# A change to a kernel

A Trainium2 kernel in Tile for eight cores. Each change is traced through the code before it is run; then its result is given, and at the end why.

## The reference

~~~python
import functools
import jax, jax.numpy as jnp
from jax import lax
import numpy as np
D_MODEL = 1024
BATCH = 1
SEQ = 256
DEPTH = 2
N_MIXERS = 2
N_SUB = 3
EPS = 1e-6
HG_KDIM = 128
HG_HEADS = D_MODEL // HG_KDIM
HG_VDIM = D_MODEL // HG_HEADS
HG_F = HG_HEADS * HG_KDIM
HG_CHUNK = 64
GM_FFN = 6 * D_MODEL
GM_HALF = GM_FFN // 2
GM_GROUPS = 8
GM_GDIM = GM_HALF // GM_GROUPS
GM_CHUNK = 128
D_FF = ((8 * D_MODEL // 3 + 127) // 128) * 128
N_HGRN = (DEPTH + 1) // 2
N_GMLP = DEPTH // 2
kernel_name = "hybrid_hgrn2_gmlp_macaron_adaln"
def rms_norm(h, g):
    hf = h.astype(jnp.float32)
    y = hf * lax.rsqrt(jnp.mean(hf * hf, axis=-1, keepdims=True) + EPS)
    return (y * g.astype(jnp.float32)).astype(h.dtype)
def layer_norm(h, g, b):
    hf = h.astype(jnp.float32)
    mu = jnp.mean(hf, axis=-1, keepdims=True)
    d = hf - mu
    y = d * lax.rsqrt(jnp.mean(d * d, axis=-1, keepdims=True) + EPS)
    return (y * g.astype(jnp.float32) + b.astype(jnp.float32)).astype(h.dtype)
def swiglu(h, w_in, w_out):
    a, b = jnp.split(h @ w_in, 2, axis=-1)
    return (jax.nn.silu(a) * b) @ w_out
def hgrn2_mix(h, w_in, w_out, out_norm, lb):
    B, S, _ = h.shape
    f32 = jnp.float32
    proj = h @ w_in
    q, f, i, g = jnp.split(proj, [HG_F, 2 * HG_F, 2 * HG_F + D_MODEL], axis=-1)
    q = jax.nn.silu(q.astype(f32))
    fx = f.astype(f32)
    log_f = jnp.logaddexp(jnp.log(lb), jnp.log1p(-lb) + jax.nn.log_sigmoid(fx))
    k = (1.0 - lb) * jax.nn.sigmoid(-fx)
    nc = S // HG_CHUNK
    def to_chunks(t, d):
        return t.reshape(B, nc, HG_CHUNK, HG_HEADS, d).transpose(1, 0, 3, 2, 4)
    qc = to_chunks(q, HG_KDIM)
    kc = to_chunks(k, HG_KDIM)
    vc = to_chunks(i.astype(f32), HG_VDIM)
    bc = jnp.cumsum(to_chunks(log_f, HG_KDIM), axis=3)
    causal = jnp.tril(jnp.ones((HG_CHUNK, HG_CHUNK), bool))[:, :, None]
    def step(state, inp):
        qb, kb, vb, bb = inp
        o_inter = jnp.einsum('bhtk,bhkv->bhtv', qb * jnp.exp(bb), state)
        diff = bb[:, :, :, None, :] - bb[:, :, None, :, :]
        decay = jnp.exp(jnp.where(causal, diff, -jnp.inf))
        scores = jnp.einsum('bhtk,bhtsk,bhsk->bhts', qb, decay, kb)
        o_intra = jnp.einsum('bhts,bhsv->bhtv', scores, vb)
        b_last = bb[:, :, -1:, :]
        k_dec = kb * jnp.exp(b_last - bb)
        new_state = state * jnp.exp(b_last[:, :, 0, :, None]) + jnp.einsum('bhsk,bhsv->bhkv', k_dec, vb)
        return new_state, o_inter + o_intra
    state0 = jnp.zeros((B, HG_HEADS, HG_KDIM, HG_VDIM), f32)
    _, o = lax.scan(step, state0, (qc, kc, vc, bc))
    o = o.transpose(1, 0, 3, 2, 4).reshape(B, S, HG_HEADS, HG_VDIM)
    gate = jax.nn.silu(g.astype(f32)).reshape(B, S, HG_HEADS, HG_VDIM)
    o = rms_norm(o, out_norm) * gate
    return o.reshape(B, S, D_MODEL).astype(h.dtype) @ w_out
def gmlp_mix(h, w_in, b_in, ln_g, ln_b, w_s, b_s, w_out):
    B, S, _ = h.shape
    z = jax.nn.gelu(h @ w_in + b_in)
    u, v = jnp.split(z, 2, axis=-1)
    v = layer_norm(v, ln_g, ln_b)
    nc = S // GM_CHUNK
    vc = v.reshape(B, nc, GM_CHUNK, GM_GROUPS, GM_GDIM)
    ws = w_s * jnp.tril(jnp.ones((GM_CHUNK, GM_CHUNK), w_s.dtype))[None]
    vm = jnp.einsum('gts,bnsgc->bntgc', ws, vc) + b_s.T[None, None, :, :, None]
    return (u * vm.reshape(B, S, GM_HALF)) @ w_out
def sublayer(x, fn, pre_g, post_g, shift, scale, gate, res_w):
    h = rms_norm(x, pre_g) * (1.0 + scale) + shift
    return x + res_w * gate * rms_norm(fn(h), post_g)
def setup_float32(seed: int = 0) -> dict:
    key = jax.random.key(0)
    ks = jax.random.split(key, 24)
    f32 = jnp.float32
    def nrm(k, shape, s):
        return s * jax.random.normal(k, shape, f32)
    return {
        "x": nrm(ks[0], (BATCH, SEQ, D_MODEL), 1.0),
        "c": nrm(ks[1], (BATCH, D_MODEL), 1.0),
        "ada_w": nrm(ks[2], (DEPTH, D_MODEL, 3 * N_SUB * D_MODEL), 0.5 * D_MODEL ** -0.5),
        "ada_b": nrm(ks[3], (DEPTH, 3 * N_SUB * D_MODEL), 0.02),
        "norm_pre": 1.0 + nrm(ks[4], (DEPTH, N_SUB, D_MODEL), 0.02),
        "norm_post": 1.0 + nrm(ks[5], (DEPTH, N_SUB, D_MODEL), 0.02),
        "ffn_w_in": nrm(ks[6], (DEPTH, 2, D_MODEL, 2 * D_FF), D_MODEL ** -0.5),
        "ffn_w_out": nrm(ks[7], (DEPTH, 2, D_FF, D_MODEL), D_FF ** -0.5),
        "hg_w_in": nrm(ks[8], (N_HGRN, D_MODEL, 2 * HG_F + 2 * D_MODEL), D_MODEL ** -0.5),
        "hg_w_out": nrm(ks[9], (N_HGRN, D_MODEL, D_MODEL), D_MODEL ** -0.5),
        "hg_out_norm": 1.0 + nrm(ks[10], (N_HGRN, HG_VDIM), 0.02),
        "hg_lb": nrm(ks[11], (DEPTH + 1, HG_F), 0.1),
        "gm_w_in": nrm(ks[12], (N_GMLP, D_MODEL, GM_FFN), D_MODEL ** -0.5),
        "gm_b_in": nrm(ks[13], (N_GMLP, GM_FFN), 0.02),
        "gm_ln_g": 1.0 + nrm(ks[14], (N_GMLP, GM_HALF), 0.02),
        "gm_ln_b": nrm(ks[15], (N_GMLP, GM_HALF), 0.02),
        "gm_w_s": nrm(ks[16], (N_GMLP, GM_GROUPS, GM_CHUNK, GM_CHUNK), GM_CHUNK ** -0.5),
        "gm_b_s": 1.0 + nrm(ks[17], (N_GMLP, GM_GROUPS, GM_CHUNK), 0.02),
        "gm_w_out": nrm(ks[18], (N_GMLP, GM_HALF, D_MODEL), GM_HALF ** -0.5),
    }
def reference_float32(x, c, ada_w, ada_b, norm_pre, norm_post, ffn_w_in, ffn_w_out,
              hg_w_in, hg_w_out, hg_out_norm, hg_lb,
              gm_w_in, gm_b_in, gm_ln_g, gm_ln_b, gm_w_s, gm_b_s, gm_w_out):
    B = x.shape[0]
    lb_all = jnp.cumsum(jax.nn.softmax(hg_lb.astype(jnp.float32), axis=0), axis=0)
    cond = jax.nn.silu(c)
    for i in range(DEPTH):
        mod = (cond @ ada_w[i] + ada_b[i]).reshape(B, 3 * N_SUB, D_MODEL)[:, :, None, :]
        j = i // N_MIXERS
        if i % N_MIXERS == 0:
            mixer = functools.partial(hgrn2_mix, w_in=hg_w_in[j], w_out=hg_w_out[j],
                                      out_norm=hg_out_norm[j], lb=lb_all[i])
        else:
            mixer = functools.partial(gmlp_mix, w_in=gm_w_in[j], b_in=gm_b_in[j], ln_g=gm_ln_g[j],
                                      ln_b=gm_ln_b[j], w_s=gm_w_s[j], b_s=gm_b_s[j], w_out=gm_w_out[j])
        fns = (functools.partial(swiglu, w_in=ffn_w_in[i, 0], w_out=ffn_w_out[i, 0]),
               mixer,
               functools.partial(swiglu, w_in=ffn_w_in[i, 1], w_out=ffn_w_out[i, 1]))
        res_ws = (0.5, 1.0, 0.5)
        for s in range(N_SUB):
            x = sublayer(x, fns[s], norm_pre[i, s], norm_post[i, s],
                         mod[:, 3 * s], mod[:, 3 * s + 1], mod[:, 3 * s + 2], res_ws[s])
    return x
_drawn_inputs = setup_float32
def setup_float32(seed=0):
    import zlib
    import numpy as np
    out = dict(_drawn_inputs(seed))
    spreads = {}
    factors = {'norm_pre': 4.254,
     'norm_post': 5.616,
     'hg_out_norm': 7.929,
     'hg_lb': 8.0,
     'gm_b_in': 8.0,
     'gm_ln_g': 8.0,
     'gm_ln_b': 8.0,
     'gm_b_s': 8.0}
    for name, (base, spread) in spreads.items():
        noise = np.random.default_rng([zlib.crc32(name.encode()), seed]).standard_normal(out[name].shape)
        drawn = base * np.exp(spread * noise) if base else spread * noise
        out[name] = __import__('jax').numpy.asarray(drawn.astype(out[name].dtype))
    for name, factor in factors.items():
        out[name] = (out[name] * factor).astype(out[name].dtype)
    return out
def setup_inputs():
    return {k: jnp.asarray(v).astype(jnp.bfloat16) for k, v in setup_float32(0).items()}
def reference(**inputs):
    out = reference_float32(**{k: v.astype(jnp.float32) for k, v in inputs.items()})
    return jax.tree.map(lambda v: v.astype(jnp.bfloat16), out)
~~~

## The kernel

This version passes the check below. Parts that the changes do not touch are left out, as marked.

~~~python
import ml_dtypes
import numpy as np
import concourse.bass as bass
from concourse import mybir
BF = mybir.dt.bfloat16
F32 = mybir.dt.float32
I32 = mybir.dt.int32
ACTF = mybir.ActivationFunctionType
OP = mybir.AluOpType
AX = mybir.AxisListType
ALL = ("core_a", "core_b", "hbm")
EPS = 1e-6
RSQRT_MAGIC = float(0x5F3759DF)
NCH = 8
FF = 352
KT = (128, 128, 96)
GC = 384
# ... lines 18 to 20 left out
def input_shard_spec():
    return {
# ... lines 23 to 27 left out
        "gm_ln_g": (None, ALL),
        "gm_ln_b": (None, ALL),
        "gm_w_s": (None, ALL, None, None),
        "gm_b_s": (None, ALL, None),
        "gm_w_out": (None, ALL, None),
    }
def _tables():
# ... lines 35 to 38 left out
    M = np.zeros((n, 8, n), np.float32)
    for l in range(7):
# ... lines 41 to 45 left out
        M[:, l] = same & right & (s < mid)
    G[:, 7] = s > t
    G[:, 8] = s <= t
    M[:, 7] = s == t
    ident = np.eye(n, dtype=np.float32)
    tri = (s <= t).astype(np.float32)
    stat = (t // 8 == s // 8) / 1024.0
    tab = np.concatenate([ident, tri, stat, G.reshape(n, -1), M.reshape(n, -1)], axis=1)
    return tab.astype(ml_dtypes.bfloat16)
def kernel(tc, ins, outs):
    nc = tc.nc
    x, out = ins["x"], outs[0]
    pid = nc.sync.partition_id()
    tab_d = nc.inline_tensor(_tables(), name="tables")
    E = mybir.EngineType
    pe, act, dve, pool, sp = nc.tensor, nc.scalar, nc.vector, nc.gpsimd, nc.sync
    with (
        tc.sbuf_pool(name="cst", bufs=1) as cp,
        tc.sbuf_pool(name="wts", bufs=1) as wp,
        tc.sbuf_pool(name="xch", bufs=1) as xp,
        tc.sbuf_pool(name="wk", bufs=2) as wk,
        tc.psum_pool(name="ps", bufs=1) as pp,
    ):
# ... lines 69 to 78 stand in the diff
        ):
            sems = list(cc.sems)
            last = [None]
            def mm(*a, **k):
                last[0] = pe.matmul(*a, **k)
            def tr(*a, **k):
                last[0] = pe.transpose(*a, **k)
            def send(dst, src, **pat):
                sem = sems.pop()
# ... lines 88 to 99 stand in the diff
                src = ins["ada_w"][i // 3, :, (i % 3) * 3072:(i % 3 + 1) * 3072]
                if eng is not None:
                    eng.dma_start(out=ada[i][:], in_=src)
# ... lines 103 to 116 stand in the diff
            adab = [cp.tile([72, 128], BF, name=f"adab{l}") for l in range(2)]
            sp.dma_start(out=adab[0][:], in_=ins["ada_b"][0].rearrange("(c d) -> c d", d=128))
            lbn = cp.tile([128, 3, 128], BF, name="lbn")
            sp.dma_start(out=lbn[:], in_=ins["hg_lb"].rearrange("(o a) b -> o a b", o=1).broadcast_to([128, 3, 128]))
            w_in = {}
            w_out = {}
            def load_ffn(i):
                l, j = i // 2, i % 2
                wi = wp.tile([128, NCH, 2, FF], BF, name=f"wi{i}", tag="wi", bufs=2)
                for k in range(NCH):
                    bulk(wi[:, k], ins["ffn_w_in"][l, j, k * 128:(k + 1) * 128, :]
                         .rearrange("p (a e) -> p a e", a=2)[:, :, bass.ds(pid * FF, FF)])
                w_in[i] = wi
                wo = wp.tile([128, 3, 1024], BF, name=f"wo{i}", tag="wo", bufs=2)
                for k in range(3):
                    for q in range(2):
# ... lines 133 to 138 stand in the diff
            sp.dma_start(out=onm[:], in_=ins["hg_out_norm"][0].rearrange("(p o) -> p o", o=1))
            hwi = wp.tile([128, NCH, 4, 128], BF, name="hwi")
            for k in range(NCH):
                bulk(hwi[:, k], ins["hg_w_in"][0, k * 128:(k + 1) * 128, :]
                     .rearrange("p (f e) -> p f e", f=4)[:, :, bass.ds(pid * 128, 128)])
            for q in range(2):
                n = 17 * 64
# ... lines 146 to 151 stand in the diff
            load_ffn(2)
            load_ada(4)
            gwi = wp.tile([128, NCH, 2, GC], BF, name="gwi")
            for k in range(NCH):
# ... lines 156 to 172 stand in the diff
                    bulk(gwo[:, k, q * 512:(q + 1) * 512], ins["gm_w_out"][0, k * 128:(k + 1) * 128, q * 512:(q + 1) * 512])
            load_ada(5)
            load_ffn(3)
            ident = tab[:, 0:128]
            tri = tab[:, 128:256]
            Gt = tab[:, 384:384 + 9 * 128]
            Mt = tab[:, 384 + 9 * 128:384 + 17 * 128].rearrange("p (l t) -> p l t", t=128)
            onesV = cp.tile([128, 128], BF, name="onesV")
            dve.memset(onesV[:], 1.0 / 128)
            ones1 = cp.tile([128, 128], BF, name="ones1")
            dve.memset(ones1[:], 1.0)
            epsc = cp.tile([128, 1], F32, name="epsc")
            dve.memset(epsc[:], EPS)
            nhalf = cp.tile([128, 1], F32, name="nhalf")
            dve.memset(nhalf[:], -0.5)
            def act_tables(name):
                act.preload_act_table_set(name)
            SILU, LN_EXP, GELU = "silu_and_others", "natural_log_exp_and_others", "gelu_apprx_tanh_and_others"
            identf = cp.tile([128, 128], F32, name="identf")
            statf = cp.tile([128, 128], F32, name="statf")
            act_tables(LN_EXP)
            ce = cp.tile([128, 1], F32, name="ce")
            act.activation(ce[:], c_sb[:], ACTF.Exp, scale=-1.0)
            dve.tensor_scalar(ce[:], ce[:], 1.0, None, OP.add)
            dve.reciprocal(ce[:], ce[:])
            cond = cp.tile([128, 1], BF, name="cond")
            dve.tensor_tensor(cond[:], ce[:], c_sb[:], OP.mult)
            dve.tensor_copy(statf[:], tab[:, 256:384])
            dve.tensor_copy(identf[:], ident)
            def warm(dst, n):
                for _ in range(n):
                    mm(dst, ident, ident, start=True, stop=True)
            def ada_mm(i):
                ps = pp.tile([128, 24], F32, name="ps_ada", tag="st")
                for j in range(24):
                    mm(ps[:, j:j + 1], ada[i][:, j * 128:(j + 1) * 128], cond[:], start=True, stop=True)
                sb = wk.tile([128, 24], F32, name="ada_sb")
                act.copy(sb[:], ps[:])
                send(modb[i][:], sb[:], repeat="R p f -> S p R f")
            def rows_to_cols(src, rows, name):
                ps = pp.tile([128, rows], BF, name="ps_rt", tag="st")
                tr(ps[:], src, tab[0:rows, 0:rows])
                sb = cp.tile([128, rows], F32, name=name)
                dve.tensor_copy(sb[:], ps[:])
                return sb
            coefs = {}
            def mods_dve(i):
                eng = dve if i == 0 else pool
                red = wk.tile([128, 24], F32, name="mods_r")
                dve.tensor_reduce(red[:], modb[i][:].rearrange("p r j -> p j r"), AX.X, OP.add)
                m = cp.tile([128, 24], F32, name=f"mods{i}")
                eng.tensor_tensor(m[:], red[:], adabT[i // 3][:, (i % 3) * 24:(i % 3 + 1) * 24], OP.add)
                ac = wk.tile([128, 2, NCH], F32, name="ac")
                eng.tensor_scalar(m[:, 8:16], m[:, 8:16], 1.0, None, OP.add)
                eng.tensor_tensor(ac[:, 0, :], m[:, 8:16], prmT[:, i * 8:i * 8 + 8], OP.mult)
                eng.tensor_tensor(ac[:, 1, :], m[:, 16:24], prmT[:, 48 + i * 8:56 + i * 8], OP.mult)
                coefs[i] = [ac, m[:, 0:8]]
# ... lines 230 to 236 stand in the diff
                ps = pp.tile([128, 2, 128], F32, name="ps_ac", tag="st")
                for j in range(2):
                    mm(ps[:, j, :], acb[:, j].rearrange("p t c -> p (t c)"), identf[:], start=True, stop=True)
                tb = wk.tile([128, 2, 128], F32, name="act")
                act.copy(tb[:], ps[:])
                coefs[i] = (tb[:, 0, :], coefs[i][1], tb[:, 1, :])
            def bc_ch(ap):
                return ap.unsqueeze(2).broadcast_to([128, NCH, 16])
            def row_sq(src, ss):
                jk = wk.tile([128, 128], BF, name="c_sq")
                act.activation(jk[:], src, ACTF.Square, accum_out=ss)
            def tok_mean(ss, n, name):
                ps = pp.tile([128, n], F32, name="ps_st", tag="st")
                mm(ps[:], statf[:], ss, start=True, stop=True)
                return ps
            def rsqrt(v, name):
                y = wk.tile([128, 1], F32, name=name)
                pool.tensor_tensor(y[:], v, nhalf[:], OP.pow)
# ... lines 255 to 308 stand in the diff
                n = len(parts)
                def unit(kt):
                    for b in range(2):
                        for d in range(4):
                            mm(po[b][:, d, :], lhs(kt, b * 4 + d), rhs(kt), start=(kt == 0 and d == 0), stop=(kt == n - 1 and d == 3), skip_group_check=True)
                        if kt < n - 1:
                            continue
                        o_v = po[b][:].rearrange("p c (s t) -> p s t c", t=16)
                        s_v = src[:, :, :, b * 4:b * 4 + 4]
                        if b == 0:
                            dve.tensor_copy(s_v, o_v)
                        else:
                            act.copy(s_v, o_v)
                    if kt == n - 1:
                        send(a2a[s][h][:], src[:].rearrange("p s t c -> p s (t c)"), rearrange="R p S f -> S p R f")
                return [lambda kt=kt: unit(kt) for kt in range(n)]
            def ffn_units(i, s, h):
                hv = h_now[h]
                hid = [wk.tile([128, 128], BF, name=f"hid{j}") for j in range(3)]
                pab = [None] * 3
                def w_unit(j, ab):
                    n = KT[j]
                    if ab == 0:
                        pab[j] = pp.tile([128, 2, 128], F32, name="ps_ab", tag=f"ab{j}")
                    p = pab[j]
                    if j == 0 and ab == 0:
                        warm(p[:, 0, :], 30 if s == 0 and h == 0 else 8)
                    for k in range(NCH):
                        mm(p[0:n, ab, :], w_in[i][:, k, ab, j * 128:j * 128 + n], hv(k), start=(k == 0), stop=(k == NCH - 1))
                def post(j):
                    n, p = KT[j], pab[j]
                    e = wk.tile([128, 128], F32, name="f_e")
                    act.activation(e[0:n, :], p[0:n, 0, :], ACTF.Silu)
                    dve.tensor_tensor(hid[j][0:n, :], e[0:n, :], p[0:n, 1, :], OP.mult)
                o = emit_out(s, h, lambda kt, ch: w_out[i][0:KT[kt], kt, ch * 128:(ch + 1) * 128],
                             lambda kt: hid[kt][0:KT[kt], :], KT)
                u = {f"{'ab'[ab]}{j}": (lambda j=j, ab=ab: w_unit(j, ab)) for j in range(3) for ab in range(2)}
                u.update({f"p{j}": (lambda j=j: post(j)) for j in range(3)})
                u.update({f"w{j}": o[j] for j in range(3)})
                return u
            def hg_setup_b():
                e = hg_keep["e"]
                sm = cp.tile([128, 128], F32, name="lb_s")
                dve.tensor_tensor(sm[:], e[:, 0, :], e[:, 1, :], OP.add)
                dve.tensor_tensor(sm[:], sm[:], e[:, 2, :], OP.add)
                dve.reciprocal(sm[:], sm[:])
                lb = cp.tile([128, 128], F32, name="lb_n")
                dve.tensor_tensor(lb[:], e[:, 0, :], sm[:], OP.mult)
                oml = cp.tile([128, 128], F32, name="oml_n")
                dve.tensor_scalar(oml[:], lb[:], -1.0, 1.0, OP.mult, OP.add)
# ... lines 359 to 361 left out
                dve.tensor_tensor(lbl[:], oml[:], lbh[:], OP.subtract)
                hg_keep["hl"] = (lb, lbh, lbl)
            def hg_setup_c():
                lb, lbh, lbl = hg_keep["hl"]
                ps = pp.tile([128, 128], F32, name="ps_lb", tag="st")
                mm(ps[:, 0:1], lbh[:], ident[:, 0:1], start=True, stop=False)
                mm(ps[:, 0:1], lbl[:], ident[:, 0:1], start=False, stop=True)
                omt = cp.tile([128, 1], F32, name="omt")
                dve.tensor_copy(omt[:], ps[:, 0:1])
                onf = cp.tile([128, 1], F32, name="onf")
                dve.tensor_copy(onf[:], onm[:])
                hg_keep["c"] = (lb, omt, onf)
                adabT[1] = rows_to_cols(adab[1][:], 72, "adabT1")
            def hg_units(s, h):
                lb, omt, onf = hg_keep["c"]
                t = {}
                hv = h_now[h]
                def u_hc():
                    t["hc"] = wk.tile([128, NCH, 128], BF, name="h_contig")
                    contig(s - 1, h, t["hc"])
                def u_nat():
                    pfi = pp.tile([128, 2, 128], F32, name="ps_fi", tag="ab0")
                    warm(pfi[:, 0, :], 8)
                    for k in range(NCH):
                        mm(pfi[:], t["hc"][:, k, :], hwi[:, k, 1:3, :], start=(k == 0), stop=(k == NCH - 1))
                    e = wk.tile([128, 128], F32, name="hg_e", tag="b6")
                    act.activation(e[:], pfi[:, 0, :], ACTF.Exp, scale=-1.0)
                    dve.tensor_scalar(e[:], e[:], BIG, None, OP.min)
                    r = wk.tile([128, 128], F32, name="hg_r", tag="b7")
                    dve.tensor_tensor(r[:], e[:], lb[:], OP.mult)
                    ln1 = wk.tile([128, 128], F32, name="hg_ln1", tag="f_e")
                    act.activation(ln1[:], e[:], ACTF.Ln, bias=1.0)
                    act.activation(r[:], r[:], ACTF.Ln, bias=1.0)
                    t.update(r=r, ln1=ln1, pfi=pfi)
                def u_nat2():
                    r, ln1, pfi = t["r"], t["ln1"], t["pfi"]
                    ln = wk.tile([128, 128], F32, name="hg_ln")
                    dve.tensor_tensor(ln[:], r[:], ln1[:], OP.subtract)
                    hi = wk.tile([128, 128], BF, name="hg_hi")
                    dve.tensor_copy(hi[:], ln[:])
# ... lines 402 to 503 left out
                u = dict(hc=u_hc, nat=u_nat, nat2=u_nat2, v=u_v, r3=u_r3, x=u_x, gt=u_g, q=lambda: u_tr(0), g=lambda: u_tr(1), f=lambda: u_tr(2), arg=u_arg, qkg=u_qkg,
                         sc=u_sc, ho=u_ho, hn=u_hn)
                (u["out"],) = emit_out(
                    s, h, lambda kt, ch: hwo[:, ch * 128:(ch + 1) * 128], lambda kt: t["oh"][:], (128,))
                return u
            gm = {}
            def gm_setup(i):
                if i == 0:
                    gm["bu"] = rows_to_cols(gbu[:], 3, "gm_bu")
                    ps = pp.tile([128, 128], BF, name="ps_wsT", tag="st")
                    tr(ps[:], gws[:], ident)
                    wsT = cp.tile([128, 128], BF, name="wsT")
                    dve.tensor_tensor(wsT[:], tri, ps[:], OP.mult)
                    gm["wsT"] = wsT
                    return
                ps2 = pp.tile([1, 128], F32, name="ps_wsum", tag="st")
                mm(ps2[:], ones1[:, 0:1], gm["wsT"][:], start=True, stop=True)
# ... lines 521 to 525 left out
                dve.tensor_tensor(wsl[:], wsr[:], wsh[:], OP.subtract)
                gm["rows"] = (wsh, wsl)
            def gm_units(s, h):
                t = {}
                hv = h_now[h]
                def u_hc():
                    t["hc"] = wk.tile([128, NCH, 128], BF, name="h_contig")
                    contig(s - 1, h, t["hc"])
                def u_v():
                    pv = pp.tile([128, GC], F32, name="ps_v", tag="ab0")
                    warm(pv[:, 0:128], 10)
                    for k in range(NCH):
                        mm(pv[:], t["hc"][:, k, :], gwi[:, k, 1, :], start=(k == 0), stop=False)
                    mm(pv[:], ones1[0:1, :], gbv[:], start=False, stop=True)
                    t["pv"] = pv
                def u_vg():
                    pv = t["pv"]
                    vg = wk.tile([128, GC], BF, name="gm_vg", tag="b0")
                    act.activation(vg[:], pv[:], ACTF.Gelu_apprx_tanh)
                    st = wk.tile([128, 6], F32, name="gm_bn")
                    dve.bn_stats(st[:], vg[:])
# ... lines 547 to 549 left out
                    dve.memset(tp[:, 0:1], float(GC))
                    dve.tensor_copy(tp[:, 1:2], mv[:, 0:1])
                    dve.tensor_scalar(tp[:, 2:3], mv[:, 1:2], float(GC), None, OP.mult)
                    send(lnst[h][:], tp[:], repeat="R p f -> S p R f")
                    t["vg"] = vg
                def u_u(j):
                    if j == 0:
                        t["pu"] = pp.tile([128, 3, 128], F32, name="ps_u", tag="ab1")
                        t["uT"] = wk.tile([128, 3, 128], BF, name="gm_uT", tag="b3")
                    pu, uT = t["pu"], t["uT"]
                    for k in range(NCH):
                        mm(pu[:, j, :], gwi[:, k, 0, j * 128:(j + 1) * 128], hv(k), start=(k == 0), stop=(k == NCH - 1))
                def u_ug():
                    for j in range(3):
                        act.activation(t["uT"][:, j, :], t["pu"][:, j, :], ACTF.Gelu_apprx_tanh, bias=gm["bu"][:, j:j + 1])
                def u_b():
                    wsh, wsl = gm["rows"]
                    t["psp"] = pp.tile([128, 3, 128], F32, name="ps_sp", tag="ab2")
                    for j in range(3):
                        gl = glb[:, j * 128:(j + 1) * 128]
                        mm(t["psp"][:, j, :], gl, wsh[:], start=(j == 0), stop=False, skip_group_check=True)
                        mm(t["psp"][:, j, :], gl, wsl[:], start=False, stop=False, skip_group_check=True)
                        mm(t["psp"][:, j, :], ones1[0:1, :], gbs[:], start=False, stop=False, skip_group_check=True)
                def u_ln():
                    mv = wk.tile([128, 2], F32, name="gm_mv2")
                    dve.bn_aggr(mv[:], lnst[h][:].rearrange("p r f -> p (r f)"))
                    dve.tensor_scalar(mv[:, 1:2], mv[:, 1:2], EPS, None, OP.add)
                    rs = rsqrt(mv[:, 1:2], "gmr")[:]
                    vh = wk.tile([128, GC], BF, name="gm_vh", tag="b5")
                    dve.scalar_tensor_tensor(vh[:], t["vg"][:], mv[:, 0:1], glg[:], OP.subtract, OP.mult)
                    wr = wk.tile([128, 128], BF, name="gm_wr")
                    dve.tensor_scalar(wr[:], gm["wsT"][:], rs, None, OP.mult)
                    t.update(vh=vh, wr=wr)
                def u_sp():
                    hid = wk.tile([128, 3, 128], BF, name="gm_hid", tag="b6")
                    for j in range(3):
                        mm(t["psp"][:, j, :], t["vh"][:, j * 128:(j + 1) * 128], t["wr"][:], start=False, stop=True, skip_group_check=True)
                        dve.tensor_tensor(hid[:, j, :], t["uT"][:, j, :], t["psp"][:, j, :], OP.mult)
                    t["hid"] = hid
                u = dict(hc=u_hc, v=u_v, vg=u_vg, ug=u_ug, u0=lambda: u_u(0), u1=lambda: u_u(1), u2=lambda: u_u(2), b=u_b, ln=u_ln, sp=u_sp)
                o = emit_out(s, h, lambda kt, ch: gwo[:, kt, ch * 128:(ch + 1) * 128], lambda kt: t["hid"][:, kt, :], (128,) * 3)
                u.update(o0=o[0], o1=o[1], o2=o[2])
                return u
            xb = [cp.tile([128, 128], BF, name=f"xb{h}") for h in range(2)]
            def chain_segs(s, h):
                t = {}
                C = coefs[s][2]
                v_old, v_new = vsq[h][s % 2], vsq[h][(s + 1) % 2]
                def c_y():
                    py = pp.tile([128, 128], F32, name="ps_y", tag=f"y{h}")
                    for r in range(8):
# ... lines 601 to 636 stand in the diff
                    dve.tensor_tensor(xa[:], xres[h][:], coefs[s + 1][0], OP.mult)
# ... lines 638 to 644 stand in the diff
                    mm(pt[:], t["hs"][:], ident, start=True, stop=True)
# ... lines 646 to 700 stand in the diff
~~~

## The check

Each version is built for the chip and then run in the instruction-level simulator with its race detector on. The run must end, and the outputs must be finite and agree with the reference within bounds. A version can fail by a data race, a semaphore race, a deadlock, NaN or inf, wrong values, a read of memory that it has not written, or a refusal by the build. The simulator fills memory that was never written with NaN and refuses most reads of bytes that still belong to an earlier tile. Tile gives a tile its slot at its first write; tiles of one tag take their slots in the order in which the code first writes them, while other ready work may be reordered; a deadlock over slots is found when the kernel is built.

## Change 1, to the kernel above

~~~diff
--- before.py
+++ after.py
@@ -69,10 +69,9 @@
         a2a = [[xp.tile([128, 8, 128], BF, name=f"a2a{s}{h}") for h in range(2)] for s in range(6)]
         agb = [[xp.tile([128, 8, NCH, 16], BF, name=f"ag{s}{h}") for h in range(2)] for s in range(6)]
         modb = [xp.tile([128, 8, 24], F32, name=f"mod{i}") for i in range(6)]
-        ag0 = [xp.tile([128, 8, NCH, 16], BF, name=f"agx{h}") for h in range(2)]
         lnst = [xp.tile([128, 8, 3], F32, name=f"lnst{h}") for h in range(2)]
         shared = [t[:] for p in a2a for t in p] + [t[:] for p in agb for t in p]
-        shared += [t[:] for t in modb + ag0 + lnst]
+        shared += [t[:] for t in modb + lnst]
         with (
             tc.collective(replica_groups=[list(range(8))], shared_outs=shared, sems=34) as cc,
             tc.manual_schedule(engines={E.PE, E.Activation, E.DVE, E.Pool, E.SP}),
@@ -88,12 +87,23 @@
                 inc = cc.remote_dma_broadcast_einops(dst, src, remote_sem=sem, **pat)
                 cc.wait_inc(sem, inc, acquire=[dst])
             flow = []
+            queue = []
             def bulk(dst, src):
+                if lazy[0]:
+                    queue.append((dst, src))
+                    return
                 d = sp.dma_start(out=dst, in_=src)
                 if len(flow) >= WINDOW and len(flow) > FREE:
                     tc.add_manual_dep(d.ins, flow[-WINDOW].ins.name, mybir.DependencyInfo(
                         mybir.DependencyClass.Sync, mybir.DependencyReason.DATA), reason="load window")
                 flow.append(d)
+            lazy = [False]
+            def pump(n):
+                for dst, src in queue[:n]:
+                    d = sp.dma_start(out=dst, in_=src)
+                    tc.add_manual_dep(d.ins, last[0].ins.name, mybir.DependencyInfo(
+                        mybir.DependencyClass.Sync, mybir.DependencyReason.DATA), reason="load pace")
+                del queue[:n]
             ada = {}
             def load_ada(i, eng=None):
                 ada[i] = wp.tile([128, 3072], BF, name=f"ada{i}", tag="ada", bufs=3)
@@ -103,14 +113,14 @@
                 else:
                     for k in range(4):
                         bulk(ada[i][:, k * 768:(k + 1) * 768], src[:, k * 768:(k + 1) * 768])
-            load_ada(0, act)
             c_sb = cp.tile([128, 1], BF, name="c_sb")
             sp.dma_start(out=c_sb[:], in_=ins["c"][0].rearrange("(p o) -> p o", o=1))
             tab = cp.tile([128, 384 + 17 * 128], BF, name="tab")
             sp.dma_start(out=tab[:, 0:384], in_=tab_d[:, 0:384])
-            xo = cp.tile([128, 2, 128], BF, name="xo")
-            for h in range(2):
-                sp.dma_start(out=xo[:, h, :], in_=x[0, bass.ds(pid * 16 + h * 128, 16), :].rearrange("t (c d) -> (t c) d", d=128))
+            xa0 = [wk.tile([128, 1024], BF, name="xall", tag="a2a_src") for h in range(2)]
+            sp.dma_start(out=xa0[0][:], in_=x[0, 0:128, :])
+            load_ada(0, sp)
+            sp.dma_start(out=xa0[1][:], in_=x[0, 128:256, :])
             prm = cp.tile([96, 128], BF, name="prm")
             sp.dma_start(out=prm[0:48, :], in_=ins["norm_pre"].rearrange("l s (c d) -> (l s c) d", d=128))
             sp.dma_start(out=prm[48:96, :], in_=ins["norm_post"].rearrange("l s (c d) -> (l s c) d", d=128))
@@ -133,6 +143,9 @@
                         bulk(wo[0:KT[k], k, q * 512:(q + 1) * 512], ins["ffn_w_out"][l, j, k * 128:k * 128 + KT[k], q * 512:(q + 1) * 512])
                 w_out[i] = wo
             load_ffn(0)
+            xo = cp.tile([128, 2, 128], BF, name="xo")
+            for h in range(2):
+                sp.dma_start(out=xo[:, h, :], in_=x[0, bass.ds(pid * 16 + h * 128, 16), :].rearrange("t (c d) -> (t c) d", d=128))
             load_ada(1)
             sp.dma_start(out=adab[1][:], in_=ins["ada_b"][1].rearrange("(c d) -> c d", d=128))
             onm = cp.tile([128, 1], BF, name="onm")
@@ -146,6 +159,7 @@
                 bulk(tab[:, 384 + q * n:384 + (q + 1) * n], tab_d[:, 384 + q * n:384 + (q + 1) * n])
             hwo = wp.tile([128, 1024], BF, name="hwo")
             bulk(hwo[:], ins["hg_w_out"][0])
+            lazy[0] = True
             load_ada(2)
             load_ffn(1)
             load_ada(3)
@@ -156,17 +170,17 @@
                 bulk(gwi[:, k], ins["gm_w_in"][0, k * 128:(k + 1) * 128, :]
                      .rearrange("p (a e) -> p a e", a=2)[:, :, bass.ds(pid * GC, GC)])
             gbu = cp.tile([3, 128], BF, name="gbu")
-            sp.dma_start(out=gbu[:], in_=ins["gm_b_in"][0, bass.ds(pid * GC, GC)].rearrange("(a b) -> a b", b=128))
+            bulk(gbu[:], ins["gm_b_in"][0, bass.ds(pid * GC, GC)].rearrange("(a b) -> a b", b=128))
             gbv = cp.tile([1, GC], BF, name="gbv")
-            sp.dma_start(out=gbv[:], in_=ins["gm_b_in"][:, bass.ds(pid * GC + 8 * GC, GC)])
+            bulk(gbv[:], ins["gm_b_in"][:, bass.ds(pid * GC + 8 * GC, GC)])
             glg = cp.tile([128, GC], BF, name="glg")
-            sp.dma_start(out=glg[:], in_=ins["gm_ln_g"].broadcast_to([128, GC]))
+            bulk(glg[:], ins["gm_ln_g"].broadcast_to([128, GC]))
             glb = cp.tile([1, GC], BF, name="glb")
-            sp.dma_start(out=glb[:], in_=ins["gm_ln_b"][:, :])
+            bulk(glb[:], ins["gm_ln_b"][:, :])
             gws = cp.tile([128, 128], BF, name="gws")
-            sp.dma_start(out=gws[:], in_=ins["gm_w_s"][0, 0])
+            bulk(gws[:], ins["gm_w_s"][0, 0])
             gbs = cp.tile([1, 128], BF, name="gbs")
-            sp.dma_start(out=gbs[:], in_=ins["gm_b_s"][0])
+            bulk(gbs[:], ins["gm_b_s"][0])
             gwo = wp.tile([128, 3, 1024], BF, name="gwo")
             for k in range(3):
                 for q in range(2):
@@ -230,7 +244,7 @@
             def mods_bc(i):
                 ac = coefs[i][0]
                 acb = wk.tile([128, 2, 16, NCH], F32, name="acb", tag="acb", bufs=1)
-                pool.tensor_copy(acb[:], ac[:].unsqueeze(2).broadcast_to([128, 2, 16, NCH]))
+                act.copy(acb[:], ac[:].unsqueeze(2).broadcast_to([128, 2, 16, NCH]))
                 coefs[i].append(acb)
             def mods_pe(i):
                 acb = coefs[i][2]
@@ -255,54 +269,63 @@
                 return y
             h_now = {}
             def publish(s, h, hb):
-                buf = agb[s][h] if s >= 0 else ag0[h]
+                buf = agb[s][h]
                 send(buf[:], hb, repeat="R p c t -> S p R c t")
                 h_now[h] = lambda ch: buf[:, :, ch, :]
             def contig(s, h, hc):
                 dve.tensor_copy(hc[:].rearrange("p c (r t) -> p r c t", t=16), agb[s][h][:])
             adabT = [None, None]
             xres = [cp.tile([128, 128], F32, name=f"xres{h}") for h in range(2)]
+            vsq = [[cp.tile([128, 1], F32, name=f"vsq{h}{q}") for q in range(2)] for h in range(2)]
+            hg_keep = {}
+            lb_max = cp.tile([128, 128], F32, name="lb_mx")
+            lb_e = cp.tile([128, 3, 128], F32, name="lb_e")
+            hg_keep["e"] = lb_e
+            def x_norm(h):
+                ss = wk.tile([128, 1], F32, name="x_ss")
+                jk = wk.tile([128, 1024], BF, name="x_sq", tag="b4")
+                act.activation(jk[:], xa0[h][:], ACTF.Square, accum_out=ss[:])
+                v = wk.tile([128, 1], F32, name="x_v")
+                dve.tensor_scalar(v[:], ss[:], 1.0 / 1024, EPS, OP.mult, OP.add)
+                r = rsqrt(v[:], "x_r")
+                xs = wk.tile([128, 1024], BF, name="x_s", tag="b1")
+                dve.tensor_scalar(xs[:], xa0[h][:], r[:], None, OP.mult)
+                pts = [pp.tile([128, 4, 128], F32, name="ps_x", tag=("y0", "y1", "o0", "o1")[h * 2 + b]) for b in range(2)]
+                for c in range(NCH):
+                    mm(pts[c // 4][:, c % 4, :], xs[:, c * 128:(c + 1) * 128], ident, start=True, stop=True)
+                return pts
+            pts = [x_norm(0)]
             ada_mm(0)
-            ss0 = [wk.tile([128, 1], F32, name="c_s0") for h in range(2)]
-            for h in range(2):
-                row_sq(xo[:, h, :], ss0[h][:])
-            vsq = [[cp.tile([128, 1], F32, name=f"vsq{h}{q}") for q in range(2)] for h in range(2)]
+            pts.append(x_norm(1))
             prmT = rows_to_cols(prm[:], 96, "prmT")
             adabT[0] = rows_to_cols(adab[0][:], 72, "adabT0")
-            r0 = []
-            for h in range(2):
-                ps = tok_mean(ss0[h][:], 1, "r0")
-                dve.tensor_scalar(vsq[h][0][:], ps[:], EPS, None, OP.add)
-                r0.append(rsqrt(vsq[h][0][:], "r0"))
-            xr, pt0 = [], []
-            for h in range(2):
-                xr.append(wk.tile([128, 128], BF, name="c_hs"))
-                act.activation(xr[h][:], xo[:, h, :], ACTF.Copy, scale=r0[h][:])
-                pt0.append(pp.tile([128, 128], F32, name="ps_pt", tag=f"y{h}"))
-                mm(pt0[h][:], xr[h][:], ident, start=True, stop=True)
-            hg_keep = {}
-            lb_max = cp.tile([128, 128], F32, name="lb_mx")
-            dve.tensor_tensor(lb_max[:], lbn[:, 0, :], lbn[:, 1, :], OP.max)
-            dve.tensor_tensor(lb_max[:], lb_max[:], lbn[:, 2, :], OP.max)
-            lb_e = cp.tile([128, 3, 128], F32, name="lb_e")
-            dve.tensor_tensor(lb_e[:], lbn[:], lb_max[:].unsqueeze(1).broadcast_to([128, 3, 128]), OP.subtract)
-            act.activation(lb_e[:], lb_e[:], ACTF.Exp)
-            hg_keep["e"] = lb_e
-            act_tables(SILU)
             half = prmT[:, 48:96].rearrange("p (l s c) -> p l s c", l=2, s=3)
             for j in (0, 2):
                 dve.tensor_scalar(half[:, :, j, :], half[:, :, j, :], 0.5, None, OP.mult)
+            dve.tensor_tensor(lb_max[:], lbn[:, 0, :], lbn[:, 1, :], OP.max)
+            dve.tensor_tensor(lb_max[:], lb_max[:], lbn[:, 2, :], OP.max)
+            dve.tensor_tensor(lb_e[:], lbn[:], lb_max[:].unsqueeze(1).broadcast_to([128, 3, 128]), OP.subtract)
+            act.activation(lb_e[:], lb_e[:], ACTF.Exp)
+            act_tables(SILU)
             mods_dve(0)
             for h in range(2):
-                pt = pt0[h][:].rearrange("p (t c) -> p c t", t=16)
-                ha = wk.tile([128, NCH, 16], F32, name="c_xa")
-                dve.tensor_tensor(ha[:], pt, bc_ch(coefs[0][0][:, 0, :]), OP.mult)
-                hb = wk.tile([128, NCH, 16], BF, name="c_hb")
-                dve.tensor_tensor(hb[:], ha[:], bc_ch(coefs[0][1]), OP.add)
-                publish(-1, h, hb[:])
+                hb = wk.tile([128, NCH, 128], BF, name="h_first", tag="h_contig")
+                ca, cb = coefs[0][0][:, 0, :], coefs[0][1]
+                for c in range(NCH):
+                    src = pts[h][c // 4][:, c % 4, :]
+                    if c % 2 == 0:
+                        dve.tensor_scalar(hb[:, c, :], src, ca[:, c:c + 1], cb[:, c:c + 1], OP.mult, OP.add)
+                    else:
+                        act.activation(hb[:, c, :], src, ACTF.Identity, scale=ca[:, c:c + 1], bias=cb[:, c:c + 1])
+                h_now[h] = lambda ch, hb=hb: hb[:, ch, :]
             mods_bc(0)
-            for h in range(2):
-                dve.tensor_copy(xres[h][:], xo[:, h, :])
+            def own_rows():
+                for h in range(2):
+                    dve.tensor_copy(xres[h][:], xo[:, h, :])
+                    ss = wk.tile([128, 1], F32, name="c_s0")
+                    row_sq(xo[:, h, :], ss[:])
+                    ps = tok_mean(ss[:], 1, "r0")
+                    dve.tensor_scalar(vsq[h][0][:], ps[:], EPS, None, OP.add)
             def emit_out(s, h, lhs, rhs, parts):
                 po = [pp.tile([128, 4, 128], F32, name="ps_o", tag=f"o{b}") for b in range(2)]
                 src = wk.tile([128, 8, 16, NCH], BF, name="a2a_src")
@@ -601,36 +624,35 @@
                         mm(py[:], a2a[s][h][:, r, :], ident, start=(r == 0), stop=(r == 7))
                     ss = wk.tile([128, 3], F32, name="c_ss")
                     row_sq(py[:], ss[:, 0:1])
-                    t.update(ss=ss, py=py)
-                def c_d():
-                    ss = t["ss"]
                     yc = wk.tile([128, 128], F32, name="c_yc")
-                    dve.tensor_tensor(yc[:], C, t["py"][:], OP.mult)
+                    dve.tensor_tensor(yc[:], C, py[:], OP.mult)
+                    t.update(ss=ss, yc=yc)
+                def c_s():
+                    ss, yc = t["ss"], t["yc"]
+                    ps = tok_mean(ss[:, 0:1], 1, "rp")
+                    v = wk.tile([128, 1], F32, name="rpv")
+                    dve.tensor_scalar(v[:], ps[:], EPS, None, OP.add)
+                    t["r"] = rsqrt(v[:], "rp")
                     if s < 5:
                         jk = wk.tile([128, 128], F32, name="c_jk")
                         dve.tensor_tensor_reduce(jk[:], xres[h][:], yc[:], 2.0, 0.0, OP.mult, OP.add, ss[:, 1:2])
                         row_sq(yc[:], ss[:, 2:3])
-                    t["yc"] = yc
-                def c_s():
-                    ps = tok_mean(t["ss"][:, 0:1], 1, "rp")
-                    v = wk.tile([128, 1], F32, name="rpv")
-                    dve.tensor_scalar(v[:], ps[:], EPS, None, OP.add)
-                    t["r"] = rsqrt(v[:], "rp")
+                        q = wk.tile([128, 1], F32, name="c_q")
+                        dve.reciprocal(q[:], v[:])
+                        t["q"] = q
                 def c_m():
-                    ps = tok_mean(t["ss"][:, 1:3], 2, "rq")
-                    t["m"] = wk.tile([128, 2], F32, name="c_m")
-                    dve.tensor_copy(t["m"][:], ps[:])
-                def c_w():
                     r = t["r"][:]
                     if s == 5:
                         xb = wk.tile([128, 128], BF, name="c_xb")
                         dve.scalar_tensor_tensor(xb[:], t["yc"][:], r, xres[h][:], OP.mult, OP.add)
                         send(agb[s][h][:].rearrange("p r c t -> p r (c t)"), xb[:], repeat="R p f -> S p R f")
                         return
-                    m = t["m"]
+                    ps = tok_mean(t["ss"][:, 1:3], 2, "rq")
+                    m = wk.tile([128, 2], F32, name="c_m")
+                    dve.tensor_copy(m[:], ps[:])
                     w = wk.tile([128, 1], F32, name="c_w")
-                    dve.scalar_tensor_tensor(w[:], m[:, 1:2], r, m[:, 0:1], OP.mult, OP.add)
-                    dve.scalar_tensor_tensor(v_new[:], w[:], r, v_old[:], OP.mult, OP.add)
+                    dve.scalar_tensor_tensor(w[:], m[:, 1:2], t["q"][:], v_old[:], OP.mult, OP.add)
+                    dve.scalar_tensor_tensor(v_new[:], m[:, 0:1], r, w[:], OP.mult, OP.add)
                     t["rq"] = rsqrt(v_new[:], "rq")
                     dve.scalar_tensor_tensor(xres[h][:], t["yc"][:], r, xres[h][:], OP.mult, OP.add)
                     xa = wk.tile([128, 128], F32, name="c_xa")
@@ -638,7 +660,7 @@
                     t["xa"] = xa
                 def c_h():
                     hs = wk.tile([128, 128], BF, name="c_hs")
-                    act.activation(hs[:], t["xa"][:], ACTF.Copy, scale=t["rq"][:])
+                    dve.tensor_scalar(hs[:], t["xa"][:], t["rq"][:], None, OP.mult)
                     t["hs"] = hs
                 def c_t():
                     pt = pp.tile([128, 128], F32, name="ps_pt", tag=f"y{h}")
@@ -646,55 +668,56 @@
                     hb = wk.tile([128, NCH, 16], BF, name="c_hb")
                     dve.tensor_tensor(hb[:], pt[:].rearrange("p (t c) -> p c t", t=16), bc_ch(coefs[s + 1][1]), OP.add)
                     publish(s, h, hb[:])
-                return dict(Y=c_y, D=c_d, S=c_s, M=c_m, W=c_w, H=c_h, T=c_t)
+                return dict(Y=c_y, S=c_s, M=c_m, H=c_h, T=c_t)
             def final(h):
                 src = agb[5][h][:].rearrange("p r c t -> p r (c t)")
                 dst = out[0, h * 128:(h + 1) * 128, :].rearrange("(r t) (c d) -> (t c) r d", t=16, d=128)
                 sp.dma_start(out=dst, in_=src)
-            FFN_ORDER = "a0 b0 p0 Y a1 S D b1 M W p1 a2 b2 p2 H w0 T w1 w2"
             def run(order, *dicts, **fns):
                 table = {}
                 for d in dicts:
                     table.update(d)
                 table.update(fns)
                 for n in order.split():
-                    if n in table:
+                    if n.isdigit():
+                        pump(int(n))
+                    elif n in table:
                         table[n]()
             def pre(p, d):
                 return {p + k: v for k, v in d.items()}
             def mods_fns(i):
-                return dict(AD=lambda: ada_mm(i), MD=lambda: (mods_dve(i), mods_bc(i)), MP=lambda: mods_pe(i))
-            def pumps():
-                return {}
+                return dict(AD=lambda: ada_mm(i), MD=lambda: mods_dve(i), MB=lambda: mods_bc(i), MP=lambda: mods_pe(i))
             def ffn(i, s, c, orders, **fns):
                 for h in range(2):
-                    run(orders[h], ffn_units(i, s, h), c, pumps(), fns)
+                    run(orders[h], ffn_units(i, s, h), c, fns)
                     c = chain_segs(s, h)
                 return c
-            PLAIN = ("a0 b0 p0 Y a1 S D b1 M W p1 a2 b2 p2 H w0 T w1 w2 AD",
-                     "MD a0 b0 p0 Y a1 S D b1 MP M W p1 a2 b2 p2 H w0 T w1 w2")
-            c = ffn(0, 0, {}, ("a0 b0 p0 a1 b1 MP0 p1 a2 b2 p2 AD w0 w1 w2 LB", "MD a0 b0 p0 Y a1 S D LC b1 MP M W p1 a2 b2 p2 H w0 T w1 w2"),
-                    MP0=lambda: mods_pe(0), LB=hg_setup_b, LC=hg_setup_c, **mods_fns(1))
+            PLAIN = ("a0 b0 p0 AD Y 3 a1 S b1 M p1 3 a2 b2 H p2 w0 T w1 w2 MD MB",
+                     "MP a0 b0 p0 Y 3 a1 S b1 M p1 3 a2 b2 H p2 w0 T w1 w2")
+            c = ffn(0, 0, {}, ("a0 b0 p0 MP0 a1 b1 p1 OR a2 b2 p2 AD w0 w1 w2 MD MB LB",
+                               "a0 b0 p0 Y a1 S b1 LC MP M p1 a2 b2 H p2 w0 T w1 w2"),
+                    MP0=lambda: mods_pe(0), OR=own_rows, LB=hg_setup_b, LC=hg_setup_c, **mods_fns(1))
             act_tables(LN_EXP)
             u = hg_units(1, 0)
-            run("q hc nat Y g f nat2 v S D r3 arg M W qkg H x T sc gt", u, c)
+            run("q hc nat Y g f 3 nat2 v S r3 arg 3 M qkg H x 3 T sc gt 3", u, c)
             w = hg_units(1, 1)
-            run("2q 2hc 1ho 2nat 2g 1hn 2f 2nat2 2v 1out 2r3 AD 2arg 2qkg 2x MD", pre("1", u), pre("2", w), mods_fns(2))
+            run("2q 2hc 1ho 2nat 3 2g 1hn 2f 3 2nat2 2v 1out 2r3 AD 2arg 3 2qkg 2x MD MB", pre("1", u), pre("2", w), mods_fns(2))
             c = chain_segs(1, 0)
-            run("Y D 2sc MP S 2gt M W 2ho H 2hn T 2out", pre("2", w), c, mods_fns(2))
+            run("Y 3 2sc MP S 2gt M 3 2ho H 2hn T 2out 3", pre("2", w), c, mods_fns(2))
             act_tables(SILU)
             c = chain_segs(1, 1)
             c = ffn(1, 2, c, PLAIN, **mods_fns(3))
             c = ffn(2, 3, c, (PLAIN[0] + " G0", "G1 " + PLAIN[1]), G0=lambda: gm_setup(0), G1=lambda: gm_setup(1), **mods_fns(4))
             act_tables(GELU)
             u = gm_units(4, 0)
-            run("u0 hc v Y vg u1 S D u2 M W ug b H ln T", u, c)
+            run("u0 hc v Y vg u1 S 3 u2 M ug b H ln 3 T", u, c)
             w = gm_units(4, 1)
-            run("2u0 1sp 2hc 2v 1o0 1o1 2vg 1o2 AD 2u1 2u2 2b 2ug MD 2ln", pre("1", u), pre("2", w), mods_fns(5))
+            run("2u0 1sp 2hc 2v 1o0 1o1 2vg 1o2 AD 4 2u1 2u2 2b 2ug MD MB 4 2ln", pre("1", u), pre("2", w), mods_fns(5))
             c = chain_segs(4, 0)
-            run("Y S D MP M 2sp W 2o0 H 2o1 T 2o2", pre("2", w), c, mods_fns(5))
+            run("Y S MP M 2sp 2o0 H 2o1 T 2o2", pre("2", w), c, mods_fns(5))
             act_tables(SILU)
             c = chain_segs(4, 1)
-            c = ffn(3, 5, c, ("a0 b0 p0 Y a1 S D b1 M W p1 a2 b2 p2 H w0 T w1 w2", "a0 b0 p0 Y a1 S D b1 p1 W a2 b2 p2 w0 w1 w2"))
-            run("Y F S D W", c, dict(F=lambda: final(0)))
+            pump(99)
+            c = ffn(3, 5, c, ("a0 b0 p0 Y a1 S b1 M p1 a2 b2 H p2 w0 T w1 w2", "a0 b0 p0 Y a1 S b1 p1 M a2 b2 p2 w0 w1 w2"))
+            run("Y F S M", c, dict(F=lambda: final(0)))
             final(1)
~~~

### Trace

1. Hunks, in order.
   - `ag0` leaves the exchange pool and `shared`.
   - `bulk` gains a `lazy` branch that appends to `queue`. `pump(n)` issues the first n entries, each dependent on `last[0]`.
   - The early loads are reordered. `xa0` is two [128,1024] BF tiles in tag `a2a_src`; `load_ada(0, sp)` replaces the act issue; `xo` loads later.
   - `lazy[0] = True` before `load_ada(2)`. The `gbu, gbv, glg, glb, gws, gbs` loads change from `sp.dma_start` to `bulk`.
   - `mods_bc` copies on act.
   - The prologue becomes `x_norm`, with PSUM tags y0, y1, o0, o1 and work tags b1, b4; `h_first` sits in tag `h_contig`; `own_rows` is new.
   - `chain_segs` merges its segments and adds `q`; `hs` is made on dve.
   - `run` treats a digit token as `pump(int(n))`; the order strings change.

2. Does dropping `ag0` leave a reader? `publish` now uses `agb[s][h]` only, and the s = -1 call is gone; the first `h_now` is a lambda over `hb`. Sends also fall by two, while `sems=34` stays, so `sems.pop()` cannot run out. Closed.

3. PSUM in `x_norm`. Each `ps_x` is 4 x 128 x 4 B = 2048 B, one bank. h=0 takes y0 and y1, h=1 takes o0 and o1. Every matmul is a complete group with `start=True, stop=True`, so clearing the bank's bits harms no open sum. The Trainium skill's PSUM page says that such a clear touches bits, not data. The output is `xs[:, c].T @ ident`, channel on partitions and token on the free axis, which is what `hb[:, c, :]` wants with `ca[:, c:c+1]` and `cb[:, c:c+1]` per partition. The `hb` builds read all four banks before `ps_o` or `ps_y` is written. Closed.

4. Slots. `xall` fills both `a2a_src` slots at 2048 B, the size of `src` (8*16*8*2). `x_norm` reads both before the first `src` write. `h_first` fills both `h_contig` slots; its last readers are the matmuls of `ffn(0)`, and `u_hc` writes the next tile of the tag after them. `lb_max` and `lb_e` are written before `LB` reads `e`. Closed.

5. The algebra in `chain_segs`. The old value was (m1*r + m0)*r + v_old; the new one is m1*q + v_old, then m0*r + that, with q = 1/v = r². `t["q"]` is set under `s < 5`, and `c_m` returns early at s == 5. In the final `"Y F S M"`, `r` is set in S before M. Closed.

6. Are the queued loads issued before their readers? A deferred load exists only once `pump` reaches it, so the queue is counted. `load_ada` with no engine makes 4 entries. `load_ffn` makes 8 for `wi` and 3*2 = 6 for `wo`, 14 together. Cumulative, with lazy on:
   - ada2: 1-4
   - ffn1: 5-18
   - ada3: 19-22
   - ffn2: 23-36
   - ada4: 37-40
   - gwi (`range(NCH)`): 41-48
   - gbu 49, gbv 50, glg 51, glb 52, gws 53, gbs 54
   - gwo: 55-60
   - ada5: 61-64
   - ffn3: 65-78

7. The pumps, by hand. Both orders of `ffn(0)` hold no digit token: 0. The first mixer string `"q hc nat Y g f 3 ... arg 3 ... x 3 T sc gt 3"` has four 3s (`r3` is not a digit string): 12. The second string has three: 21. `AD` there needs ada2, entry 4, and 12 or more are out: good. The third, `"Y 3 2sc ... M 3 ... 2out 3"`, adds 9: 30. `ffn(1, 2, ...)` needs entry 18 for its weights and 22 for ada3: good. PLAIN has two 3s per half, so `ffn(1)` adds 12: 42. `ffn(2, 3, ...)` needs 36, and its `AD` needs 40: good.

8. The first half of `ffn(2)` runs `PLAIN[0] + " G0"`. Its two 3s bring the count to 48, and `G0` follows as the last token of that half. `G0` is `gm_setup(0)`: `gm["bu"] = rows_to_cols(gbu[:], 3, "gm_bu")`, then `tr(ps[:], gws[:], ident)`. The `gbu` load is entry 49 and the `gws` load is entry 53. Does anything else write them? `gbu` and `gws` are plain `cp.tile` allocations whose only writers are those `bulk` calls, now in the queue. Nothing between the start and `G0` clears `lazy`, and `pump(99)` comes only before `ffn(3)`. The entries are issued by the 3s of the second half, after the `G1` that opens it. So the transposes are traced on PE before any write to their inputs. A dependency tracker can order a later write behind an earlier read, but it cannot supply a read with a write not yet issued.

9. Is the count secure? Entry 48 is the last gwi slice, so three pumped at a time land exactly on the edge: gbu is missed by one and gws by five. An error of five in the count would be needed to close it, and each loop bound is printed (`range(4)`, `range(NCH)`, `range(3)` by `range(2)`). The previous version issued both loads with `sp.dma_start` at the top, so they were ordered before the reader.

10. The same test further on. After `ffn(2)` the count is 54, and the first gm string adds 6: 60. `gbv`, `glg`, `glb`, `gbs` and `gwo` (60) are out in time. The next string is `"... 1vg"`-like in shape: `2vg 1o2 AD 4`, where `AD` is `ada_mm(5)` reading `ada[5]`, entries 61-64, and the `4` that issues them comes after it. That is a second read ahead of its write, of the same kind. `wi3` and `wo3` end at 78 and are flushed by `pump(99)`: good.

11. Weighing. Banks, slots, operand layout and the algebra close. What remains is certain on every schedule: `gm_setup(0)` transposes `gbu` and `gws` before their loads exist, and `ada_mm(5)` does likewise with `ada[5]`. The first is met first. The forecast is a refused read of bytes that no instruction has written, with NaN as the less likely way for the same fault to show.

Verdict before the run: it reads memory that it has not written, or goes out of bounds (chance of passing: 4 in 100).

### Result

The version produced NaN or inf.

~~~text
concourse.bass_interp.WorkerFailure: Worker process crashed during simulation: 1 (exit code 1), 3 (exit code 1), 6 (exit code 1), 7 (exit code 1), 8 (exit code 1)
Worker 1 raised bass_rust.NonfiniteError: ps_rt_1765 has 384 nan elements, 100%
(The other workers' errors are in this exception's `raised`, and on stderr.)
~~~

## Trying a fix

Steps 8 and 9 found it. The 384 NaN of `ps_rt_1765`, 100%, fit the [128, 3] output of `rows_to_cols(gbu[:], 3, "gm_bu")`. `G0` runs at count 48, before entries 49 and 53. Six more there also cure step 10: `AD` then meets 66, past 64.

~~~diff
--- before.py
+++ after.py
@@ -708,5 +708,5 @@
             c = chain_segs(1, 1)
             c = ffn(1, 2, c, PLAIN, **mods_fns(3))
-            c = ffn(2, 3, c, (PLAIN[0] + " G0", "G1 " + PLAIN[1]), G0=lambda: gm_setup(0), G1=lambda: gm_setup(1), **mods_fns(4))
+            c = ffn(2, 3, c, (PLAIN[0] + " 6 G0", "G1 " + PLAIN[1]), G0=lambda: gm_setup(0), G1=lambda: gm_setup(1), **mods_fns(4))
             act_tables(GELU)
             u = gm_units(4, 0)
~~~

Count 54 stands before `G0`, 60 after `ffn(2)`, and 66 before `AD` of stage 5, so `gbu`, `gws` and `ada[5]` are all written first. Entries 65 and 66 now start `wi3` earlier, but its slot's last reader, `ffn(1)`, is behind. The dependency that `pump` gives the six loads is on a matmul already traced, so it closes no cycle. The remaining risk is a later fault in stages 4 and 5 that the NaN hid. Chance of passing: 86 in 100.

The patched version passed the check.

The run confirms the cure on the simulator (the patched version was not run on a chip): `gbu`, `gws` and `ada[5]` are issued ahead of their readers. It does not show step 10's read alone, since one edit mends both. The deferred queue stays whole. What is given up is slack at `G0`, whose transposes now wait for loads issued after the last `w2` matmul. `AD` keeps a margin of two entries.

## Why change 1 failed

The deciding rule is in the code: with `lazy[0]` set, `pump` is the only issuer of a queued load, so a reader traced ahead of its token has no write to wait for. Before the change, `sp.dma_start` at the top issued these loads first.

A chip would be harmed, by the code (not run): the transpose would take stale SBUF bytes as the bias `gm["bu"]`, since the only load follows the read.

The trace in hindsight. The forecast named the right fault, a read of `gbu` before its load, but not the form in which it showed. Step 8 decided it, with the counts of steps 6 and 7, which hold on a recount.

Step 11 is false in "a refused read of bytes that no instruction has written, with NaN as the less likely way": NaN was the way. Step 10 misquotes in "`"... 1vg"`-like in shape": no `1vg` is printed; the string reads "1o1 2vg 1o2 AD 4". Its finding holds by the code: 60 pumped, `ada[5]` at 61 to 64. No run showed that fault, since the first one ended the failing run and the patched version has neither.

To carry over. When loads are deferred to a queue drained by count tokens in an order string, number each queue entry, add up the tokens before each reader, and check that every queued load, the small constants behind the weights included, is issued before the first instruction that reads it.
